# A change to a kernel

A Trainium2 kernel in raw Bass. Each change is traced through the code before it is run; then its result is given, and at the end why.

## The inputs

From the reference program:

~~~python
D_MODEL = 1024
BATCH = 1
SEQ = 512
DEPTH = 2
GRID_W = 64
CTX_LEN = 256
HEAD_DIM = 64
NA_HEADS = 6
NA_DIM = NA_HEADS * HEAD_DIM
NA_ROWS = 8
NA_COLS = 16
NA_QBLOCK = 16
NA_KSPAN = 32
HG_HEADS = 6
HG_DK = 64
HG_DV = 64
HG_DIM = HG_HEADS * HG_DV
HG_CHUNK = 64
CONV_DIM = 256
CONV_WIDTH = 3
MIX_DIM = NA_DIM + HG_DIM + CONV_DIM
N_EXPERTS = 16
EXPERT_DIM = 512
EC_CAPACITY_FACTOR = 2
ROPE_BASE = 10000.0
NORM_EPS = 1e-6
N_MOD = 6
N_A_LAYERS = DEPTH // 2
N_B_LAYERS = DEPTH - N_A_LAYERS
A_HEADS = D_MODEL // (2 * HEAD_DIM)
A_VDIM = 2 * HEAD_DIM
A_QK_WIDTH = A_HEADS * 2 * HEAD_DIM
A_V_WIDTH = A_HEADS * A_VDIM
B_HEADS = D_MODEL // HEAD_DIM
B_WIDTH = B_HEADS * HEAD_DIM
FFN_HIDDEN = 256 * ((8 * D_MODEL // 3 + 255) // 256)
BLOCK_Q = 128
NUM_BUCKETS = 32
MAX_DISTANCE = 128
N_MOD_2 = 9
EPS = 1e-6
_drawn_inputs = setup_inputs
def setup_inputs(seed=0):
    out = dict(first_inputs(seed))
    for name, value in second_inputs(seed + 1).items():
        if name != "x":
            out[name + "_2"] = value
    return out
def setup_inputs(seed=0):
    import zlib
    import numpy as np
    out = dict(_drawn_inputs(seed))
    spreads = {}
    factors = {'na_q_norm': 8.0,
     'na_k_norm': 8.0,
     'na_rpb': 6.395,
     'hg_norm': 3.269,
     'norm_g_2': 7.381,
     'a_lambda_2': 37.638,
     'a_subln_g_2': 25.517,
     'kv_ada_b_2': 7.976,
     'kv_norm_g_2': 8.0,
     'final_g_2': 8.079}
    for name, (base, spread) in spreads.items():
        noise = np.random.default_rng([zlib.crc32(name.encode()), seed]).standard_normal(out[name].shape)
        drawn = base * np.exp(spread * noise) if base else spread * noise
        out[name] = jnp.asarray(drawn.astype(out[name].dtype))
    for name, factor in factors.items():
        out[name] = (out[name] * factor).astype(out[name].dtype)
    return out
~~~

## The kernel

This version passes the check below. Parts that the changes do not touch are left out, as marked.

~~~python
from contextlib import ExitStack
import numpy as np
import concourse.bass as bass
from concourse import mybir
F32 = mybir.dt.float32
I32 = mybir.dt.int32
U32 = mybir.dt.uint32
F32R = mybir.dt.float32r
ALU = mybir.AluOpType
ACT = mybir.ActivationFunctionType
AX = mybir.AxisListType.X
P = 128
D = 1024
KT = D // P
NLAT, NCTX = 512, 256
# ... lines 16 to 20 left out
GRID_W, NA_ROWS, NA_COLS = 64, 8, 16
# ... lines 22 to 31 left out
FT = FFN // P
FT_TILES = -(-FT // KT)
A_HEADS, B_HEADS = 8, 16
# ... lines 35 to 38 left out
TILE = KT * P
# ... lines 40 to 60 left out
PCOL, N_PARAM = param_columns()
# ... lines 62 to 95 left out
def bias_tables(rpb):
# ... lines 97 to 99 left out
    for j, tiles in ((0, (3, 0)), (1, (0, 1)), (3, (2, 3))):
        qc = BLOCK * j + p % BLOCK
        first = np.clip(qc - NA_COLS // 2, 0, GRID_W - NA_COLS)
# ... lines 103 to 135 left out
FIRST = {}
_g = 0
for _name, _count in PLAN:
    FIRST[_name] = _g
# ... lines 140 to 144 left out
class Signal:
    def __init__(self, ctx, nc, name):
        self.sem = ctx.enter_context(nc.semaphore(name))
        self.count = 0
    def reserve(self, n):
        base = self.count
        self.count += n
        return base
def build(nc, wtile, wahead, wmod, wshift, conds, params, consts, rope, onehot, biases, x_in, out, dbg=None, dbg_name="X", upto=99, limit=10 ** 9):
    with ExitStack() as ctx:
        def sb(name, n):
            return ctx.enter_context(nc.sbuf_tensor(name, [P, n], F32))
# ... lines 157 to 160 left out
        X = sb_split("X", KT * NTOK)
        H = sb_split("H", 8192)
        ring = sb_split("ring", SLOTS * TILE)
        PB = sb_split("PB", 23552)
# ... lines 165 to 175 left out
        rb = spare[:, 0:NTOK]
        X_R, H_R, ring_R, PB_R, small_R, spare_R = (nc.alloc_sbuf_tensor_at(f"{name}_r", [P, n], F32R, offset=byte) for name, (byte, n) in (*((x, at_byte[x]) for x in ("X", "H", "ring", "PB", "small", "spare")),))
# ... lines 178 to 181 left out
        x_save = nc.dram_tensor("x_save", (P, KT * NTOK), F32, kind="Internal").ap()
# ... lines 183 to 186 left out
        frow_save = nc.dram_tensor("frow_save", (1, B_HEADS * NLAT), F32, kind="Internal").ap()
        sig = lambda name: Signal(ctx, nc, name)
# ... lines 189 to 229 left out
        tile_normed, tile_high = sig("tile_normed"), sig("tile_high")
        square_ready, square_added, squares_summed = sig("square_ready"), sig("square_added"), sig("squares_summed")
        norm_ready, root_ready = sig("norm_ready"), sig("root_ready")
        kv_saved, kv_loaded = sig("kv_saved"), sig("kv_loaded")
        rel_in, rel_ready, rel_saved, rel_loaded = sig("rel_in"), sig("rel_ready"), sig("rel_saved"), sig("rel_loaded")
        rel_spread, input_added = sig("rel_spread"), sig("input_added")
        lam_ready = sig("lam_ready")
        forget_summed, forget_taken, forget_log, forget_ready = sig("forget_summed"), sig("forget_taken"), sig("forget_log"), sig("forget_ready")
        forget_high, forget_low, forget_kept = sig("forget_high"), sig("forget_low"), sig("forget_kept")
        forget_turned, bias_near, bias_far = sig("forget_turned"), sig("bias_near"), sig("bias_far")
        out_squared, out_scale, out_scaled, out_turned = sig("out_squared"), sig("out_scale"), sig("out_scaled"), sig("out_turned")
        out_bounded = sig("out_bounded")
        expo_ready, decay_ready, cell_ready = sig("expo_ready"), sig("decay_ready"), sig("cell_ready")
        prod_ready, hid_split = sig("prod_ready"), sig("hid_split")
        gate_log, gate_low, gate_key, gate_sig = sig("gate_log"), sig("gate_low"), sig("gate_key"), sig("gate_sig")
        gate_full, scan_ready = sig("gate_full"), sig("scan_ready")
        between_copied, between_cleared = sig("between_copied"), sig("between_cleared")
# ... lines 247 to 252 left out
        pr = lambda name, i=0, n=1: par[:, PCOL[name] + i:PCOL[name] + i + n]
# ... lines 254 to 259 left out
        mcol = lambda which, i: mods[cur[0]][:, 72 * which + i:72 * which + i + 1]
# ... lines 261 to 266 left out
        COND_FFN = Xv[:, 0:4, NLAT:NTOK]
        MOD_FFN = [quarters(spare[:, 0:TILE]), quarters(spare[:, TILE:2 * TILE]), Xv[:, 4:8, NLAT:NTOK]]
# ... lines 269 to 298 left out
        def _(sp):
# ... lines 300 to 303 left out
            def rows(i):
                sp.dma_start(X[:, 2 * i * NTOK:2 * (i + 1) * NTOK], x_in[:, 2 * i * NTOK:2 * (i + 1) * NTOK]).then_inc(x_in_part[i].sem, 16)
            sp.dma_start(PB[:, N_PT * NTOK:N_PT * NTOK + 2 * D], conds[:, 0:2 * D].broadcast_to([P, 2 * D])).then_inc(cond_loaded.sem, 16)
# ... lines 307 to 322 left out
            def refill(i, count):
                for j in range(count):
                    g = j + i * SLOTS
                    sp.wait_ge(tile_used, g - SLOTS + 1)
                    src = wtile[g] if isinstance(g, int) else wtile[bass.ds(g, 1)].rearrange("o p n -> (o p) n")
                    sp.dma_start(slot(j), src).then_inc(loaded[j], 16)
# ... lines 329 to 343 left out
        class Modulation:
            def __init__(self, runs, buffers, crows, steps, ready=0):
                self.jobs = [(MOD_FIRST[name] + i, which, col + i, width) for name, first, n, which, col, width in runs for i in range(first, first + n)]
                self.buffers, self.crows, self.steps, self.ready = buffers, crows, steps, ready
                n, nb = len(self.jobs), len(buffers)
                self.base = [mod_in[b].reserve(16 * len(range(b, n, nb))) for b in range(nb)]
                self.b_used = mod_used.reserve(n)
# ... lines 351 to 367 left out
        def begin(squares):
# ... lines 369 to 379 left out
            def sca(eng):
                eng.dma_start(OH[0:N_BUCKETS + 1, :], onehot[0:N_BUCKETS + 1, :]).then_inc(rel_in.sem, 16)
                eng.wait_ge(cond_loaded.sem, n_cond)
                for i in range(2):
                    row = PB[:, N_PT * NTOK + i * D:N_PT * NTOK + (i + 1) * D]
                    nc.scalar.activation(row, row, ACT.Silu).then_inc(cond_ready.sem, 1)
                eng.wait_ge(params_in.sem, n_par)
                nc.scalar.activation(pr("cond", 0, 16), pr("cond", 0, 16), ACT.Silu).then_inc(cond_columns.sem, 1)
                nc.scalar.preload_act_table_set(LOG_EXP)
                eng.wait_ge(part_ready.sem, step)
                nc.scalar.activation(tiny[:, 12:24], tiny[:, 0:12], ACT.Exp).then_inc(part_used.sem, 1)
# ... lines 391 to 395 left out
            def vec(eng):
# ... lines 397 to 429 left out
        class LoadedSquares:
            banks, on_gpsimd = (6, 7), False
            def __init__(self):
                self.b_ready, self.b_sum = square_ready.reserve(KT), squares_summed.reserve(1)
                self.b_root = root_ready.count
                self.b_saved = cond_saved.reserve(16) + 16
            def sca(self, eng, before_last):
                for k in range(KT):
                    if k % 2 == 0:
                        eng.wait_ge(x_in_part[k // 2].sem, 16)
                    nc.scalar.activation(Hv[:, k, :], Xv[:, k, :], ACT.Square).then_inc(square_ready.sem, 1)
                eng.dma_start(COND_3, conds[:, 2 * D:3 * D].broadcast_to([P, D])).then_inc(cond_loaded.sem, 16)
                before_last(eng)
# ... lines 443 to 488 left out
        WIDE = ((part(H, 0, NTOK), part(X, 0, NTOK)), (part(H_R, 0, NTOK), part(X_R, 0, NTOK)))
        SLIM = ((part(H, 0, NLAT), part(H, KT * NLAT, NLAT)), (part(H_R, 0, NLAT), part(H_R, KT * NLAT, NLAT)))
        OVER = ((part(PB, 0, NLAT), part(PB, KT * NLAT, NLAT)), (part(PB_R, 0, NLAT), part(PB_R, KT * NLAT, NLAT)))
# ... lines 492 to 499 left out
            def __init__(self, updated, with_ctx, buffers, banks=(6, 7), last=(1, 1), by_part=False, freed=None, moved=None, taken=0):
                self.taken = taken
                self.updated, self.buffers, self.banks, self.freed, self.moved = updated, buffers, banks, freed, moved
                self.parts = token_parts(with_ctx)
                self.direct = [KT - last[w] for _, _, w in self.parts]
                order = [(k, w) for w in range(len(self.parts)) for k in range(KT)] if by_part else [(k, w) for k in range(KT) for w in range(len(self.parts))]
                self.order, self.place = order, {x: i for i, x in enumerate(order)}
                self.adds = [(k, w) for k, w in order if 1 <= k < self.direct[w]]
                self.added = {x: i for i, x in enumerate(self.adds)}
                self.b_ready, self.b_added, self.b_sum = square_ready.reserve(len(order)), square_added.reserve(len(self.adds)), squares_summed.reserve(1)
                self.total = [spare[:, 1280 + a:1280 + b] for a, b, w in self.parts]
                self.on_gpsimd = max(self.direct) == 0
            def square(self, k, w):
                return self.buffers[w][k % len(self.buffers[w])]
            def sca(self, eng, before_last):
                nc.scalar.preload_act_table_set(LOG_EXP)
                for k, w in self.order:
                    if k < self.taken:
                        continue
                    if (k, w) == (KT - 1, 0) and not self.on_gpsimd:
                        before_last(eng)
                    self.one(eng, k, w)
# ... lines 522 to 559 left out
        def norm_modulate(weight, shift, scale, with_ctx, squares, split=None, temp=None, saved=None, weights=None, flowing=True, loads=None, emitted=None, awake=True):
# ... lines 561 to 625 left out
        class NextNorm:
            def __init__(self, weight, shift, scale, weights):
                self.weight, self.shift, self.scale, self.weights = weight, shift, scale, weights
                self.ready, self.highs, self.lows = norm_ready.reserve(KT), tile_high.reserve(KT), tile_normed.reserve(KT)
            def vec(self, eng):
                V(eng, nc.vector.scalar_tensor_tensor(coef[:, 0:KT], mods[cur[0]][:, self.scale:self.scale + KT], 1.0, self.weight, ALU.add, ALU.mult))
                for k in range(KT):
                    nc.vector.scalar_tensor_tensor(SLIM_TEMP(k, 0, NLAT), Xv[:, k, 0:NLAT], coef[:, k:k + 1], rb[:, 0:NLAT], ALU.mult, ALU.mult).then_inc(norm_ready.sem, 1)
                for j in range(2):
                    self.weights[1](eng, j)
                for k in range(KT):
                    eng.wait_ge(tile_high.sem, self.highs + k + 1)
                    nc.vector.scalar_tensor_tensor(SLIM[1][1](k, 0, NLAT), SLIM_TEMP(k, 0, NLAT), mcol(0, self.shift + k), SLIM[1][0](k, 0, NLAT).bitcast(F32),
                                                   ALU.add, ALU.subtract).then_inc(tile_normed.sem, 1)
            def sca(self, eng):
                for k in range(KT):
                    eng.wait_ge(norm_ready.sem, self.ready + k + 1)
                    nc.scalar.activation(SLIM[1][0](k, 0, NLAT), SLIM_TEMP(k, 0, NLAT), ACT.Identity, bias=mcol(0, self.shift + k)).then_inc(tile_high.sem, 1)
                for j in range(2):
                    self.weights[0](eng, j)
# ... lines 646 to 648 left out
        SLIM_TEMP = part(H, KT * NLAT, NLAT)
        OVER_TEMP = part(PB, KT * NLAT, NLAT)
        WIDE_TEMP = part(PB, 8 * NTOK, NTOK)
        def first_pair(eng, weights, out, src, parts, normed, order=range(KT), after=None):
            halves = [weights[3](eng, j) for j in range(2)]
            for x, k in enumerate(order):
                eng.wait_ge(tile_high.sem, normed[0] + x + 1)
# ... lines 656 to 661 left out
            for j in range(2):
                for x, k in enumerate(order):
                    if j == 0:
                        eng.wait_ge(tile_normed.sem, normed[1] + x + 1)
# ... lines 666 to 668 left out
        def weight_parts(g0, n, high=lambda j: small_R[:, (j % 2) * TILE:(j % 2 + 1) * TILE], ahead=2, settled=None):
            low = lambda g: ring_R[:, (g % SLOTS) * TILE:(g % SLOTS + 1) * TILE]
            hi0, lo0 = high_ready.reserve(n), low_ready.reserve(n)
            def split_high(eng, j, copy=nc.scalar.copy):
                filled(eng, g0 + j)
                if j >= ahead:
                    eng.wait_ge(tile_used, g0 + j - ahead + 1)
                elif settled is not None:
                    eng.wait_ge(tile_used, settled)
                copy(high(j), slot(g0 + j)).then_inc(high_ready.sem, 1)
            def split_low(eng, j):
                eng.wait_ge(high_ready.sem, hi0 + j + 1)
                nc.vector.tensor_tensor(low(g0 + j), slot(g0 + j), high(j).bitcast(F32), ALU.subtract).then_inc(low_ready.sem, 1)
# ... lines 682 to 691 left out
        def project(name, first, n, src, dest, with_ctx, scale=1.0, weights=None, normed=None, beside=None, form=None, loads=None, inside=None, more=0, early=None, ahead=None):
            g0 = FIRST[name] + first
            form = form or (lambda j: (ACT.Copy, scale))
            both = [form(j)[0] != ACT.Copy for j in range(n)]
            on_dve = [with_ctx[j] and not both[j] for j in range(n)]
# ... lines 697 to 722 left out
            def sca(eng):
                for j in range(0 if weights else 2):
                    split_high(eng, j)
                for j in range(n):
# ... lines 727 to 732 left out
                    eng.wait_ge(tile_used, g0 + j + 1)
# ... lines 734 to 742 left out
            def vec(eng):
                for j in range(0 if weights else 2):
                    split_low(eng, j)
                for j in range(n):
                    if j + 2 < n + more:
                        split_low(eng, j + 2)
                    if on_dve[j]:
                        eng.wait_ge(tile_used, g0 + j + 1)
# ... lines 751 to 761 left out
            def fetch(eng):
                if early is not None:
                    early(eng)
                else:
                    eng.wait_ge(tile_normed.sem, normed[1] + 1)
# ... lines 767 to 769 left out
        def project_rows(name, first, groups, width, src, dest, n_tok, weights, freed, beside=None, inside=None, following=None, ahead=None):
            g0 = FIRST[name] + first
# ... lines 772 to 813 left out
            def sca(eng):
                for j in range(n):
# ... lines 816 to 825 left out
                    if j % 4 == 3:
                        eng.wait_ge(tile_used, g0 + j + 1)
# ... lines 828 to 832 left out
            def vec(eng):
                for j in range(n):
                    if j >= 2:
                        split_low(eng, first + j)
                    if beside is not None and j == 1:
                        beside.magnitude(eng)
                    if beside is not None and j == 4:
                        beside.running(eng)
                    if inside is not None and j in (4, 5, 6):
                        inside.rotate(eng, 2 * j - 8)
                        inside.rotate(eng, 2 * j - 7)
                if following is not None:
                    following.vec(eng)
                if ahead is not None:
# ... lines 847 to 858 stand in the diff
            turned = lambda k: bank[4 + k % 4]
            def ten(eng):
                for k in range(KT if rows else 0):
                    if k >= 4:
                        eng.wait_ge(tile_normed.sem, normed[1] + k - 3)
                    for t in range(4):
                        mm = nc.tensor.transpose(turned(k)[:, t * P:(t + 1) * P], rows[0](k, t), ident)
                    mm.then_inc(out_turned.sem, 1)
                first_pair(eng, weights, lambda j, w: bank[2 * j + w], parts_at, lambda j: parts, normed, order, after)
                for j in range(2, KT):
                    eng.wait_ge(dve_freed.sem, fv + j - 1)
                    for w_part, x_parts in passes(eng, j):
                        last = len(x_parts) == 1
                        for k in range(KT):
                            for x in x_parts:
                                for a, e, w in parts:
                                    mm = nc.tensor.matmul(bank[2 * (j % 2) + w][:, 0:e - a], w_part[:, k * P:(k + 1) * P], parts_at[1][x](k, a, e),
# ... lines 876 to 882 stand in the diff
                        eng.wait_ge(out_turned.sem, bt + k + 1)
                        ins = nc.scalar.activation(parts_at[1][0](k, 0, end), turned(k), ACT.Copy, scale=rows[1])
                    else:
                        ins = nc.scalar.copy(parts_at[1][0](k, 0, end), src[:, k, 0:end])
                    ins.then_inc(tile_high.sem, 1)
                for j in range(2, KT):
# ... lines 889 to 895 stand in the diff
                    high = parts_at[1][0](k, 0, end).bitcast(F32)
                    if rows:
                        ins = nc.vector.scalar_tensor_tensor(parts_at[1][1](k, 0, end), turned(k), rows[1], high, ALU.mult, ALU.subtract)
                    else:
                        ins = nc.vector.tensor_tensor(parts_at[1][1](k, 0, end), src[:, k, 0:end], high, ALU.subtract)
                    ins.then_inc(tile_normed.sem, 1)
                if loaded_x is not None:
                    eng.wait_ge(x_loaded.sem, loaded_x)
                for j in range(KT):
                    if j + 2 < KT:
                        split_low(eng, j + 2)
                    eng.wait_ge(tile_used, g0 + j + 1)
                    for a, e, w in parts:
                        ins = nc.vector.scalar_tensor_tensor(Xv[:, j, a:e], bank[2 * (j % 2) + w][:, 0:e - a], gate(w, j),
# ... lines 910 to 912 left out
        class InputTiles:
            def __init__(self, l, need_ctx, mods_done):
                self.l, self.mods_done = l, mods_done
                self.end = NTOK if need_ctx else NLAT
                self.items = [(T_Q + i, pr("qn", l), token_parts(need_ctx)) for i in range(3)] + [(T_K + i, pr("kn", l), token_parts(True)) for i in range(3)]
                self.n = len(self.items)
                self.b_sq, self.b_sum, self.b_read, self.b_root, self.b_sc = (z.reserve(self.n) for z in (head_squared, head_summed, head_read, head_root, head_scaled))
                self.rope, self.moved, self.conv = rope_loaded.reserve(16) + 16, rope_moved.reserve(128) + 128, conv_moved.reserve(16) + 16
                for z in bias_loaded:
                    z.reserve(16)
                self.turned = head_scaled.reserve(2 * NA_TILES) + NA_TILES
                self.saved = values_moved.reserve(96) + 16
                self.values = self.saved + 80
# ... lines 926 to 939 left out
            def sca(self, eng, j):
                i, odd = divmod(j - 10, 2)
                if odd or not 0 <= i < self.n:
                    return
                work, end = self.work(i), self.items[i][2][-1][1]
                eng.wait_ge(head_summed.sem, self.b_sum + i + 1)
                for a, b, w in self.items[i][2]:
                    ins = nc.scalar.activation(work[:, a:b], bank[4 + w][:, 0:b - a], ACT.Ln, bias=cn("eps", 0, 1), scale=1.0 / DH)
                ins.then_inc(head_read.sem, 1)
                eng.wait_ge(head_read.sem, self.b_read + i + 1)
                nc.scalar.activation(work[:, 0:end], work[:, 0:end], ACT.Exp, scale=-0.5).then_inc(head_root.sem, 1)
            def squares(self, eng, j):
# ... lines 952 to 954 left out
                tile, _, parts = self.items[i]
# ... lines 956 to 964 left out
            def vec(self, eng, j):
                if 6 <= j < 16:
                    self.conv_step(eng, *divmod(j - 6, 5))
                i, odd = divmod(j - 10, 2)
                if odd or not 0 <= i < self.n:
                    return
                tile, weight, parts = self.items[i]
                end = parts[-1][1]
                eng.wait_ge(head_root.sem, self.b_root + i + 1)
                nc.vector.scalar_tensor_tensor(pt(tile, 0, end), pt(tile, 0, end), weight, self.work(i)[:, 0:end], ALU.mult, ALU.mult).then_inc(head_scaled.sem, 1)
            def conv_step(self, eng, i, step):
# ... lines 976 to 978 left out
                parts = token_parts(end == NTOK)
# ... lines 980 to 1036 left out
            def move(self, eng):
                end = self.end
                eng.wait_ge(tile_used, FIRST[f"win_{self.l}"] + N_PT + 8)
# ... lines 1040 to 1043 left out
                if self.l == 0:
                    eng.wait_ge(rel_saved.sem, 16)
                    eng.dma_start(rel_rows, rel_once.broadcast_to([A_HEADS, P, REL_W])).then_inc(rel_spread.sem, 16)
        ROPE = H[:, KT * NTOK:KT * NTOK + 2 * NLAT]
        QK = PB[:, T_Q * NTOK:(T_Q + 6) * NTOK].rearrange("p (k t) -> p k t", k=6)
        TURNED = PB[:, T_CC * NTOK:(T_CC + 4) * NTOK].rearrange("p (k t) -> p k t", k=6)
# ... lines 1050 to 1056 stand in the diff
            b_sr, b_tk = B(scores_ready), B(scores_taken)
            b_mx, b_ex, b_or, b_oc = B(max_ready), B(exp_ready), B(out_ready), B(out_copied)
            sets = lambda u: sc_sets[u % NS]
            rounds = lambda u: [range(r, min(r + 4, 2 * units[u]["nk"] // P)) for r in range(0, 2 * units[u]["nk"] // P, 4)]
            tb = turn_banks
# ... lines 1062 to 1065 left out
            turned = [units[u]["out"] is None for u in range(n)]
# ... lines 1067 to 1128 left out
            def sca(eng):
# ... lines 1130 to 1135 left out
                for u in range(n):
                    for r, tiles in enumerate(rounds(u)):
                        if r % 2 == 0 or odd_on_act:
                            ready, copied_, first = ((probsT_ready, probsT_copied, b_ta + n_a[u]), (hidT_ready, hidT_copied, b_td + n_d[u]))[r % 2]
                            eng.wait_ge(ready.sem, first + r // 2 + 1)
                            if u >= 2:
                                eng.wait_ge(out_ready.sem, b_or + u - 1)
                            nc.scalar.copy(ET[u % 2][:, tiles[0] * P:(tiles[-1] + 1) * P], bank[tb[r % 2]][:, 0:len(tiles) * P]).then_inc(copied_.sem, 1)
                    exponentials(eng, u + 1)
# ... lines 1145 to 1151 stand in the diff
                    outputs[2](eng)
            def maxima(eng, u):
                if u >= n:
                    return
# ... lines 1156 to 1161 left out
                units[u]["pre"](eng, Sv(u), sets(u)).then_inc(scores_taken.sem, 1)
                eng.wait_ge(scores_taken.sem, b_tk + u + 1)
                nc.vector.tensor_reduce(mx(u), Sv(u), AX, ALU.max, negate=True).then_inc(max_ready.sem, 1)
            def vec(eng):
                for u in range(n + 2):
# ... lines 1167 to 1171 left out
                    if u < n:
                        for r, tiles in enumerate(rounds(u)):
                            if r % 2 and not odd_on_act:
# ... lines 1175 to 1177 left out
                                nc.vector.tensor_copy(ET[u % 2][:, tiles[0] * P:(tiles[-1] + 1) * P], bank[tb[1]][:, 0:len(tiles) * P]).then_inc(hidT_copied.sem, 1)
                    if u >= 2:
                        x = u - 2
                        w = units[x]["width"]
                        eng.wait_ge(out_ready.sem, b_or + x + 1)
                        if turned[x]:
                            eng.wait_ge(scale_copied.sem, b_sc + n_t[x] + 1)
                            dst = units[x]["dst"]
                            flat = (lambda ap: ap) if len(dst.shape) == 2 else (lambda ap: ap.rearrange("p (r c) -> p r c", c=BLOCK))
                            ins = nc.vector.tensor_tensor(dst, flat(ob(x)[:, 0:P]), flat(scale(x)), ALU.mult)
                        else:
                            eng.wait_ge(recip_ready.sem, b_rc + x + 1)
                            ins = units[x]["out"](eng, ob(x)[:, 0:2 * w].rearrange("p (m e) -> p m e", m=2), sm(x))
# ... lines 1191 to 1196 stand in the diff
                    outputs[3](eng)
            def run(ready, values=lambda eng: None, moves=None):
                stage(flowing=True, tensor=lambda eng: ten(eng, ready, values), scalar=sca, vector=vec, **(dict(gpsimd=moves) if moves is not None else {}))
            return (lambda eng: scores(eng, 0)), (lambda eng: exponentials(eng, 0)), (lambda eng: maxima(eng, 0)), run
        SN = [PB[:, 2 * NTOK:2 * NTOK + 4 * LOCAL], X[:, 2 * BIAS_PAIR:2 * BIAS_PAIR + 4 * LOCAL]]
        EN = [PB[:, 4 * NTOK:4 * NTOK + 4 * LOCAL], H[:, KT * NTOK:KT * NTOK + 4 * LOCAL]]
# ... lines 1203 to 1210 left out
        def neighbourhood(l):
            units = []
            for pair in range(NA_TILES):
                for j in range(NLAT // P):
# ... lines 1215 to 1221 left out
                    def pre(eng, S, bs, pair=pair, j=j, table=table):
                        if j == 0:
                            eng.wait_ge(bias_loaded[pair].sem, 16 * (l + 1))
# ... lines 1225 to 1234 left out
        def context_attention():
            units = []
# ... lines 1237 to 1247 left out
        def recurrence(l, need_ctx, moved, reload, weights):
# ... lines 1249 to 1254 left out
            NC = TT
# ... lines 1256 to 1285 left out
            order = [[4, 5, 0, 1, 2, 3], [5, 4, 3, 2, 1, 0]]
            units = [(c, v, order[d][v], d, i) for c, (d, i) in enumerate(cells) for v in range(NC)]
# ... lines 1288 to 1305 left out
            normed = tile_high.reserve(KT), tile_normed.reserve(KT)
# ... lines 1307 to 1319 left out
            def ten(eng):
                def scores(u):
# ... lines 1322 to 1326 left out
                    if wanted[u]:
# ... lines 1328 to 1333 left out
                        for m, half in enumerate(halves):
                            lv = levels(c)[m]
                            keys = padded(c) if m == 2 else lv
                            for base in range(0, P, 2 * half):
                                kb, qb = base + half * d, base + half * (1 - d)
                                row, rows = (kb, half) if m < 2 else (base, 2 * half)
# ... lines 1340 to 1365 left out
                def output(u):
# ... lines 1367 to 1404 left out
            def sca(eng):
# ... lines 1406 to 1742 left out
            def __init__(self, l, with_ctx, b_no):
                self.l, self.with_ctx, self.b_no = l, with_ctx, b_no
                self.ntt = TT if with_ctx else NLAT // P
                self.rows = CAP_LAT + (CAP_CTX if with_ctx else 0)
                self.n_tok = 2 * self.ntt
                self.parts = token_parts(with_ctx)
                self.b_rs, self.b_rc = router_summed.reserve(1), router_copied.reserve(len(self.parts))
                self.b_lg, self.b_sh, self.b_ex, self.b_af, self.b_at = (z.reserve(1) for z in (logits_ready, shift_ready, exp_ready, aff_ready, affT_ready))
                self.b_pk, self.b_pt, self.b_ix = (z.reserve(1) for z in (pick_ready, pickT_ready, index_ready))
                self.b_tk, self.b_tc, self.b_ts = tok_ready.reserve(self.n_tok), tok_copied.reserve(self.n_tok), tok_stored.reserve(16 * self.ntt)
                self.logits = bank[0][:, 0:self.ntt * N_EXP].rearrange("p (t e) -> p t e", t=self.ntt)
                self.row_of = picks[0:self.rows, 0:N_EXP].bitcast(U32) if with_ctx else picks[:, 0:N_EXP // 2].bitcast(U32)
# ... lines 1755 to 1792 left out
            def sca(self, eng):
                eng.wait_ge(router_summed.sem, self.b_rs + 1)
                nc.scalar.copy(self.by_expert[:, 0:NLAT], bank[7]).then_inc(router_copied.sem, 1)
                eng.wait_ge(shift_ready.sem, self.b_sh + 1)
                nc.scalar.activation(self.aff[:, 0:self.ntt, :], self.aff[:, 0:self.ntt, :], ACT.Exp).then_inc(exp_ready.sem, 1)
                for u in range(self.n_tok):
                    t, half = divmod(u, 2)
                    eng.wait_ge(tok_ready.sem, self.b_tk + u + 1)
                    nc.scalar.copy(self.HT[:, t, 512 * half:512 * half + 512], bank[self.tok_bank[u % 4]][:, :]).then_inc(tok_copied.sem, 1)
# ... lines 1802 to 2075 left out
        def latent_experts(l, with_ctx, b_no):
# ... lines 2077 to 2178 left out
            def sca(eng):
# ... lines 2180 to 2183 left out
                def put(e):
# ... lines 2185 to 2188 left out
                    for s in range(2):
                        at = slice(M * s, M * s + M)
                        nc.scalar.activation(high[e // 2 % 2][r, 512 * s:512 * s + 512], bank[6 + e % 2][at, :], ACT.Copy, scale=gate_of[at, e:e + 1]).then_inc(mix_high.sem, 1)
# ... lines 2192 to 2202 left out
            def vec(eng):
# ... lines 2204 to 2213 left out
                def add(g, k):
                    eng.wait_ge(mix_summed.sem, b_ms + KT * g + k + 1)
                    nc.vector.scalar_tensor_tensor(Xv[:, k, 0:NLAT], mix_bank(g, k), mcol(0, 40 + k), Xv[:, k, 0:NLAT], ALU.mult, ALU.add).then_inc(mix_added.sem, 1)
# ... lines 2217 to 2231 left out
            def poo(eng):
                def bring(v):
                    for x in range(bounds[v], bounds[v + 1]):
                        eng.dma_start(places[x], wahead[x]).then_inc(ahead_in[v].sem, 16)
                eng.wait_ge(tile_used, g0)
# ... lines 2237 to 2250 left out
        def swiglu_weights(l, s):
            high = [small_R[:, 0:TILE], PB_R[:, 2 * FT * NLAT:2 * FT * NLAT + TILE]]
            first = FIRST[f"ffi_{l}{s}"]
            return weight_parts(first, 2 * FT + KT * FT_TILES, lambda j: high[j % 2], settled=first - (1 if (l, s) != (0, 0) else 0))
        def swiglu(l, s, gate, weights, normed, squares, beside=None, freed=None):
            g0 = FIRST[f"ffi_{l}{s}"]
# ... lines 2257 to 2294 left out
            def sca(eng):
                for p in range(FT):
                    split_high(eng, 2 * p + 2)
                    eng.wait_ge(tile_used, g0 + 2 * p + 1)
                    if p >= 2:
                        eng.wait_ge(hid_split.sem, b_hs + p - 1)
                    nc.scalar.activation(SGF[p % 2], bank[2 * (p % 2)][:, :], ACT.Silu).then_inc(gate_ready.sem, 1)
                    split_high(eng, 2 * p + 3)
                    eng.wait_ge(prod_ready.sem, b_pr + p + 1)
                    nc.scalar.copy(hid(0, p), SGF[p % 2]).then_inc(hid_ready.sem, 1)
                for t in range(2, n_out):
                    split_high(eng, n_in + t)
                    if t >= 5 and t % FT_TILES == 2:
                        squares.early(eng, t // FT_TILES - 1)
            def vec(eng):
                for p in range(FT):
# ... lines 2311 to 2313 left out
                    eng.wait_ge(tile_used, g0 + 2 * p + 2)
# ... lines 2315 to 2337 left out
            def fetch(eng):
                eng.wait_ge(tile_normed.sem, normed[1] + KT)
                beside[0].fetch(eng)
            stage(flowing=True, tensor=ten, scalar=sca, vector=vec, **(dict(gpsimd=fetch) if beside is not None else {}))
        QK2 = lambda i: PB[:, i * NLAT:(i + 1) * NLAT]
        V2 = PB[:, 8192:8192 + 4096].rearrange("p (t n) -> p t n", t=4)
        S3 = [PB[:, 16384 + b * 2 * NLAT:16384 + (b + 1) * 2 * NLAT] for b in range(2)]
        ET3 = [PB[:, 18432 + b * 2 * NLAT:18432 + (b + 1) * 2 * NLAT] for b in range(2)]
        BT2 = PB[:, 20480:20480 + 2048].rearrange("p (h n) -> p h n", h=A_HEADS)
        OTOK = H[:, 0:4096].rearrange("p (j n) -> p j n", j=4)
        SQ = H[:, 4096:4608].rearrange("p (j n) -> p j n", j=4)
        KV = PB[:, 11776:11776 + 8192]
        O4 = PB[:, 4096:8192].rearrange("p (k t) -> p k t", k=KT)
        S4 = [PB[:, 8192 + b * 2 * NLAT:8192 + (b + 1) * 2 * NLAT] for b in range(2)]
        ET4 = [PB[:, 20480 + b * 2 * NLAT:20480 + (b + 1) * 2 * NLAT] for b in range(2)]
# ... lines 2353 to 2358 stand in the diff
            units = []
            for h in range(A_HEADS):
                for j in (range(4) if h % 2 == 0 else range(3, -1, -1)):
                    nk = (j + 1) * P
                    far = max(0, nk - 2 * P)
                    def pre(eng, S, bs, h=h, nk=nk, far=far):
                        if (h, nk) == (0, P):
                            eng.wait_ge(rel_loaded.sem, rel_end)
                        if far:
                            nc.vector.tensor_scalar(S[:, :, 0:far], two_banks(bs, nk)[:, :, 0:far], DH ** -0.5, BT2[:, h, 0:1], ALU.mult, ALU.add)
                        bias = BT2[:, h, 2 * P - (nk - far):2 * P].unsqueeze(1).broadcast_to([P, 2, nk - far])
                        return nc.vector.scalar_tensor_tensor(S[:, :, far:nk], two_banks(bs, nk)[:, :, far:nk], DH ** -0.5, bias, ALU.mult, ALU.add)
# ... lines 2371 to 2382 left out
            tok_rows = lambda h, j: OTOK[:, j, h * P:(h + 1) * P]
            BIG = 2.0 ** 62
            def on_act(eng, u):
# ... lines 2386 to 2408 left out
            def on_dve(eng, u, copied):
# ... lines 2410 to 2428 left out
            def last_on_act(eng):
                squares(eng, A_HEADS - 1)
                roots(eng, GROUPS - 1)
                scaled(eng, A_HEADS - 2)
                scaled(eng, A_HEADS - 1)
# ... lines 2434 to 2443 stand in the diff
            following = next_norm()
            freed = project("kvw", 0, 8, OVER, lambda j, w: KV[:, j * NLAT:(j + 1) * NLAT], no_ctx(8), weights=weights, normed=normed, inside=Forget, more=2)
            project_rows("kvw", 8, 2, 512, OVER, lambda c, t: KV[:, 4096 + t * D + 512 * c:4096 + t * D + 512 * c + 512], 4, weights, freed, Forget, following=following)
            return following
        class Forget:
            high, low = PB_R[:, 20480:20656], PB_R[:, 20736:20912]
            z, t1, t2 = (PB[0:B_HEADS, a:a + NLAT] for a in (20992, 21504, 22016))
# ... lines 2451 to 2456 left out
            def sca(eng, j):
                if j == 2:
                    nc.scalar.copy(Forget.high, pr("fgate_w", 0, 176)).then_inc(forget_high.sem, 1)
            def vec(eng, j):
                if j == 4:
                    eng.wait_ge(forget_high.sem, 1)
                    nc.vector.tensor_tensor(Forget.low, pr("fgate_w", 0, 176), Forget.high.bitcast(F32), ALU.subtract).then_inc(forget_low.sem, 1)
# ... lines 2464 to 2476 left out
            def logarithm(eng):
                eng.wait_ge(forget_taken.sem, 1)
                A(eng, nc.scalar.activation(Forget.t1, Forget.t1, ACT.Exp))
                nc.scalar.activation(Forget.t1, Forget.t1, ACT.Ln, bias=con[0:B_HEADS, CCOL["ones"]:CCOL["ones"] + 1]).then_inc(forget_log.sem, 1)
# ... lines 2481 to 2485 left out
            def turn(eng):
# ... lines 2487 to 2489 left out
                mm.then_inc(forget_turned.sem, 1)
            def keep(eng):
                eng.dma_start(kv_save, KV).then_inc(kv_saved.sem, 16)
                eng.wait_ge(forget_ready.sem, 1)
                eng.dma_start(frow_save.rearrange("o (h t) -> (o h) t", h=B_HEADS), Forget.z).then_inc(kv_saved.sem, 16)
                eng.wait_ge(forget_turned.sem, 1)
                nc.scalar.copy(FQ.rearrange("p j h -> p (j h)"), bank[3][:, 0:4 * B_HEADS]).then_inc(forget_kept.sem, 1)
        def load_shared(eng):
            eng.wait_ge(kv_saved.sem, 32)
            eng.dma_start(KV, kv_save).then_inc(kv_loaded.sem, 16)
            eng.dma_start(FK[0].rearrange("p h k -> p (h k)"), frow_save[:, 0:2 * NLAT].broadcast_to([P, 2 * NLAT])).then_inc(bias_near.sem, 16)
        def load_relative(eng):
            eng.wait_ge(rel_spread.sem, 16)
# ... lines 2503 to 2517 stand in the diff
                            ins = nc.vector.scalar_tensor_tensor(S[:, m, :], row, FQ[:, j, h:h + 1], bank[bs[m]][:, 0:nk], ALU.add, ALU.add)
                        V(eng, ins)
                        causal = cn("causal", 0, P).unsqueeze(1).broadcast_to([P, 2, P])
                        return nc.vector.tensor_tensor(S[:, :, nk - P:nk], S[:, :, nk - P:nk], causal, ALU.add)
                    units.append(dict(
# ... lines 2523 to 2529 stand in the diff
                first_scores(eng)
# ... lines 2531 to 2537 stand in the diff
            need_ctx = l < DEPTH - 1
            cur[0] = l
            if upto <= 1: break
            if l:
                saved = x_saved.reserve(32) + 32
                cond_in = cond_loaded.reserve(16) + 16
                def keep(eng, k, w):
# ... lines 2545 to 2547 left out
                    if w == 1 and k == 7:
                        eng.dma_start(PB[:, N_PT * NTOK:N_PT * NTOK + 3 * D], cond_save.broadcast_to([P, 3 * D])).then_inc(cond_loaded.sem, 16)
# ... lines 2550 to 2554 left out
            normed = norm_modulate(pr("norm1", 8 * l, 8), 0, 8, True, squares, WIDE, WIDE_TEMP, saved if l else None, weights, loads=None if l else squares.loads, awake=l > 0)
# ... lines 2556 to 2568 left out
            freed = project(f"win_{l}", 0, N_PT, WIDE, dest(IN_ORDER), [need_ctx or j not in n_ctx_free for j in range(N_PT)],
                            weights=weights, normed=normed, beside=besides[l], inside=inside, more=2, early=None if l else lambda eng: eng.wait_ge(root_ready.sem, squares.b_root + 1),
                            form=lambda j: (ACT.Silu, 1.0) if j >= T_G else (ACT.Copy, DH ** -0.5 if T_HQ <= j < T_F else 1.0))
            if upto <= 3: break
            first_scores, first_exponentials, first_maxima, attend = attention(neighbourhood(l) + (context_attention() if need_ctx else []), SN, EN, rb[:, 0:256], [(2, 3), (0, 1)], (4, 5), True)
# ... lines 2574 to 2576 left out
            copied = project_rows(f"win_{l}", N_PT, 2, NA_DIM, WIDE, lambda c, t: (VN, VI)[c][:, t, :], TT, weights, freed, None, inside,
                                  ahead=(rotated_scores, first_exponentials, first_maxima))
# ... lines 2579 to 2589 left out
            begun = recurrence(l, need_ctx, inside.conv, lambda eng, l=l: eng.dma_start(X[:, :], x_save if l else x_in).then_inc(x_loaded.sem, 16), weights)
# ... lines 2591 to 2597 left out
        if upto >= 20:
            for l in range(DEPTH):
                cur[0] = l
                if l == 1:
                    following = shared_kv(squares, lambda: NextNorm(pr("norm_g", 24 * l, 8), 0, 8, swiglu_weights(l, 0)))
                    normed, weights = (following.highs, following.lows), following.weights
                else:
                    cond_in = cond_loaded.reserve(64) + 64
                    def restore(eng, k, w):
                        if k < 4:
                            eng.dma_start(Xv[:, k, NLAT:NTOK], cond_save[:, 2 * D + 256 * k:2 * D + 256 * (k + 1)].broadcast_to([P, 256])).then_inc(cond_loaded.sem, 16)
                    weights = swiglu_weights(l, 0)
                    squares = Squares(updated, False, [lines(PB, 5120, KT, NLAT)], (5, 0), (KT, 1), True, lambda eng: updated(eng, 1, 0), restore)
                    normed = norm_modulate(pr("norm_g", 24 * l, 8), 0, 8, False, squares, SLIM, SLIM_TEMP, None, weights)
                first = (Modulation([("mod2_0", 16, 56, 0, 0, 1), ("mod2_1", 0, 24, 1, 0, 1)], MOD_FFN, [COND_FFN], 2 * FT, cond_in),
                         [(0, 1, 16, 56, pr("ada_b", 16, 56)), (1, 1, 0, 24, pr("ada_b", 72, 24))]) if l == 0 else None
                squares = Squares(None, False, SLIM_SQUARES, taken=KT - 1)
                swiglu(l, 0, 16, weights, normed, squares, first, (kv_saved.sem, 32) if l else None)
# ... lines 2616 to 2618 left out
                normed = norm_modulate(pr("norm_g", 24 * l + 8, 8), 24, 32, False, squares, SLIM, SLIM_TEMP, None, weights,
# ... lines 2620 to 2624 left out
                normed = norm_modulate(pr("norm_g", 24 * l + 16, 8), 48, 56, False, squares, SLIM, SLIM_TEMP, None, weights)
# ... lines 2626 to 2662 left out
def expert_tiles(gate, up, down):
    ins = [np.concatenate([row_tiles(g), row_tiles(u)]) for g, u in zip(gate, up)]
    outs = [w.reshape(4, P, TILE) for w in down]
    order = [ins[0]]
# ... lines 2667 to 2669 left out
def lay_out(inputs):
    a = {k: np.asarray(v) for k, v in inputs.items()}
    fam = {}
    for l in range(DEPTH):
# ... lines 2674 to 2678 left out
        if l:
            ahead = np.array([is_ahead(i) for i in range(12 * N_EXP)])
            wahead, fam[f"exp_{l}"] = fam[f"exp_{l}"][ahead], fam[f"exp_{l}"][~ahead]
        fam[f"mod2_{l}"] = turned_tiles(a["ada_w_2"][l])
        for s in range(2):
            order = np.arange(2 * FT).reshape(2, FT).T.ravel()
# ... lines 2685 to 2689 left out
    fam["wo0"], fam["wq"], fam["wo1"] = (feature_tiles(a[n][0]) for n in ("a_w_o_2", "b_w_q_2", "b_w_o_2"))
# ... lines 2691 to 2723 left out
~~~

## The check

Each version is built for the chip and then run in the instruction-level simulator with its race detector on. The run must end, and the outputs must be finite and agree with the reference within bounds. A version can fail by a data race, a semaphore race, a deadlock, NaN or inf, wrong values, a read of memory that it has not written, or a refusal by the build. The simulator fills memory that was never written with NaN and refuses most reads of bytes that still belong to an earlier tile. The race detector takes semaphore waits and drains, with what follows from them, as order. Queue order serves between TensorE's matmuls and transposes, except in the row-tile case below; on another engine it does not order a compute instruction's write after an earlier compute instruction's read, whatever the distance. It also counts as data races, when nothing orders them, two engines on one PSUM bank and 32-partition quadrant, reads included; two matmuls from different row tiles of one tiling mode into one bank and quadrant; and two Pool instructions in which different Q7 cores both read or both write the same 16 partitions, the cores being counted from each operand's start partition. A wait on an engine's compute instruction covers its earlier compute instructions. Most reads of SBUF or PSUM bytes last written under another tensor's name are refused, padding included.

## Change 1, to the kernel above

~~~diff
--- before.py
+++ after.py
@@ -847,12 +847,12 @@
                     ahead[2](eng)
             stage(flowing=True, tensor=ten, scalar=sca, vector=vec, **(dict(gpsimd=inside.fetch) if inside is not None else {}))
             return fa + n_tok * groups
-        def residual(name, src, gate, with_ctx, parts_at, squares, loaded_x=None, rows=None, begun=None):
+        def residual(name, src, gate, with_ctx, parts_at, squares, loaded_x=None, rows=None, begun=None, split=None):
             g0 = FIRST[name]
             fv = dve_freed.reserve(KT)
             squares.updated = lambda eng, k, w: eng.wait_ge(dve_freed.sem, fv + k + 1)
             parts = token_parts(with_ctx)
-            normed, weights, order, after = begun or ((tile_high.reserve(KT), tile_normed.reserve(KT)), weight_parts(g0, KT), range(KT), None)
+            normed, weights, order, after = begun or ((tile_high.reserve(KT), tile_normed.reserve(KT)), split or weight_parts(g0, KT), range(KT), None)
             split_high, split_low, passes, _ = weights
             end = NTOK if with_ctx else NLAT
             bt = out_turned.reserve(KT) if rows else 0
@@ -876,7 +876,7 @@
                                                           start=(not last and k == 0 and x == 0), stop=(last and k == KT - 1))
                     mm.then_inc(tile_used, 1)
             def sca(eng):
-                for j in range(0 if begun else 2):
+                for j in range(0 if begun or split else 2):
                     split_high(eng, j)
                 for k in range(0 if begun else KT):
                     if rows:
@@ -889,7 +889,7 @@
                     split_high(eng, j)
                     squares.early(eng, j - 2)
             def vec(eng):
-                for j in range(0 if begun else 2):
+                for j in range(0 if begun or split else 2):
                     split_low(eng, j)
                 for k in range(0 if begun else KT):
                     eng.wait_ge(tile_high.sem, normed[0] + k + 1)
@@ -1050,7 +1050,7 @@
         QP = [H[:, 7168:7168 + NLAT], H[:, 7680:7680 + NLAT], PB[:, 23040:23040 + NLAT]]
         VP = [PB[:, (T_Q + t) * NTOK:(T_Q + t) * NTOK + NA_DIM] for t in range(3)] + [PB[:, 2 * NTOK + 4 * LOCAL:2 * NTOK + 4 * LOCAL + NA_DIM]]
         BT = [spare[:, 256:256 + BIAS_PAIR], X[:, 0:BIAS_PAIR], X[:, BIAS_PAIR:2 * BIAS_PAIR]]
-        def attention(units, S, ET, stats, sc_sets, turn_banks, odd_on_act=False, outputs=None):
+        def attention(units, S, ET, stats, sc_sets, turn_banks, odd_on_act=False, outputs=None, beside=None):
             n = len(units)
             NS = len(sc_sets)
             B = lambda s, k=n: s.reserve(k)
@@ -1145,7 +1145,11 @@
                     copy_scale(u - 1)
                     if outputs is not None and u >= 3:
                         outputs[0](eng, u - 3)
+                    if beside is not None:
+                        beside.sca(eng, u)
                 copy_scale(n - 1)
+                if beside is not None:
+                    beside.sca(eng, n)
                 if outputs is not None:
                     for u in range(n - 3, n):
                         outputs[0](eng, u)
@@ -1191,6 +1195,8 @@
                         ins.then_inc(out_copied.sem, 1)
                     if outputs is not None and u >= 4:
                         outputs[1](eng, u - 4, b_oc + u - 3)
+                    if beside is not None:
+                        beside.vec(eng, u)
                 if outputs is not None:
                     for u in range(n - 2, n):
                         outputs[1](eng, u, b_oc + u + 1)
@@ -2353,6 +2359,16 @@
         FK = [PB[:, 22528:23552].rearrange("p (h k) -> p h k", h=2), H[:, 0:(B_HEADS - 2) * NLAT].rearrange("p (h k) -> p h k", h=B_HEADS - 2)]
         FQ = X[:, NLAT:NLAT + 4 * B_HEADS].rearrange("p (j h) -> p j h", j=4)
         no_ctx = lambda n: [False] * n
+        class OutputWeights:
+            def __init__(self, name, places, units):
+                high = [PB_R[:, a:a + TILE] for a in places]
+                self.parts, self.first = weight_parts(FIRST[name], KT, lambda j: high[j % 2]), units - 2
+            def sca(self, eng, u):
+                if 0 <= u - self.first < 2:
+                    self.parts[0](eng, u - self.first)
+            def vec(self, eng, u):
+                if 0 <= u - self.first - 1 < 2:
+                    self.parts[1](eng, u - self.first - 1)
         def differential(weights, normed, taken):
             freed = project("qkv", 0, 16, SLIM, lambda j, w: QK2(j), no_ctx(16), weights=weights, normed=normed, more=2)
             rel_end = 16
@@ -2434,10 +2450,11 @@
             def last_on_dve(eng):
                 bounds(eng, GROUPS - 1)
                 factors(eng, GROUPS - 1)
-            *ahead, attend = attention(units, S3, ET3, rb[:, 0:128], [(4, 5), (0, 1)], (2, 3), True, (on_act, on_dve, last_on_act, last_on_dve))
+            output = OutputWeights("wo0", (12288, 13312), len(units))
+            *ahead, attend = attention(units, S3, ET3, rb[:, 0:128], [(4, 5), (0, 1)], (2, 3), True, (on_act, on_dve, last_on_act, last_on_dve), output)
             copied = project_rows("qkv", 16, 2, 512, SLIM, lambda c, t: V2[:, t, 512 * c:512 * c + 512], 4, weights, freed, ahead=ahead)
             attend(lambda eng: eng.wait_ge(act_freed.sem, copied))
-            residual("wo0", None, lambda w, j: mcol(0, 40 + j), False, OVER, taken, rows=(lambda k, t: tok_rows(k, t), pr("subln")))
+            residual("wo0", None, lambda w, j: mcol(0, 40 + j), False, OVER, taken, rows=(lambda k, t: tok_rows(k, t), pr("subln")), split=output.parts)
         def shared_kv(squares, next_norm):
             weights = weight_parts(FIRST["kvw"], 16, settled=FIRST["kvw"] - 1)
             normed = norm_modulate(pr("kv_g", 0, 8), 72, 80, False, squares, OVER, OVER_TEMP, None, weights)
@@ -2503,15 +2520,16 @@
             eng.dma_start(BT2, bass.AP(tensor=rel_rows.tensor, offset=P - 1, ap=[[REL_W - 1, P], [P * REL_W, A_HEADS], [1, 2 * P]])).then_inc(rel_loaded.sem, 16)
         def forgetting(weights, normed, squares):
             def far_rows(eng):
-                eng.dma_start(FK[1].rearrange("p h k -> p (h k)"), frow_save[:, 2 * NLAT:].broadcast_to([P, (B_HEADS - 2) * NLAT])).then_inc(bias_far.sem, 16)
+                for a, b in ((0, 2), (2, B_HEADS - 2)):
+                    eng.dma_start(FK[1][:, a:b, :].rearrange("p h k -> p (h k)"), frow_save[:, (2 + a) * NLAT:(2 + b) * NLAT].broadcast_to([P, (b - a) * NLAT])).then_inc(bias_far.sem, 16)
             V3 = KV[:, 4096:8192].rearrange("p (t n) -> p t n", t=4)
             units = []
             for pair in range(B_HEADS // 2):
                 for j in (range(4) if pair % 2 == 0 else range(3, -1, -1)):
                     nk = (j + 1) * P
                     def pre(eng, S, bs, pair=pair, j=j, nk=nk):
-                        if (pair, j) in ((0, 0), (1, 3)):
-                            eng.wait_ge((bias_near, bias_far)[pair].sem, 16)
+                        if (pair, j) in ((0, 0), (1, 3), (2, 0)):
+                            eng.wait_ge((bias_near, bias_far, bias_far)[pair].sem, 16 * max(pair, 1))
                         for m in range(2):
                             h = 2 * pair + m
                             row = FK[0][:, h, 0:nk] if h < 2 else FK[1][:, h - 2, 0:nk]
@@ -2523,7 +2541,8 @@
                         nk=nk, width=DH, pre=pre, out=None, dst=O4[:, pair, j * P:(j + 1) * P],
                         qk=[(m, 0, nk, QK2(pair)[64 * m:64 * m + 64, j * P:(j + 1) * P], KV[64 * m:64 * m + 64, pair * NLAT:pair * NLAT + nk]) for m in range(2)],
                         pv=lambda m, t, pair=pair: V3[:, t, (2 * pair + m) * DH:(2 * pair + m + 1) * DH]))
-            first_scores, first_exponentials, first_maxima, attend = attention(units, S4, ET4, rb[:, 0:128], [(4, 5), (0, 1)], (2, 3), True)
+            output = OutputWeights("wo1", (22528, 10240), len(units))
+            first_scores, first_exponentials, first_maxima, attend = attention(units, S4, ET4, rb[:, 0:128], [(4, 5), (0, 1)], (2, 3), True, beside=output)
             def shared_scores(eng):
                 eng.wait_ge(act_freed.sem, act_freed.count - 7)
                 eng.wait_ge(kv_loaded.sem, 16)
@@ -2531,7 +2550,7 @@
             freed = project("wq", 0, 8, SLIM, lambda j, w: QK2(j), no_ctx(8), scale=DH ** -0.5, weights=weights, normed=normed,
                             loads=far_rows, ahead=(shared_scores, first_exponentials, first_maxima))
             attend(lambda eng: eng.wait_ge(act_freed.sem, freed[0]))
-            residual("wo1", O4, lambda w, j: mcol(0, 40 + j), False, SLIM, squares)
+            residual("wo1", O4, lambda w, j: mcol(0, 40 + j), False, SLIM, squares, split=output.parts)
         first_squares = LoadedSquares()
         begin(first_squares)
         for l in range(DEPTH):
~~~

### Trace

1. The diff, hunk by hunk.
- `residual` gains `split`, used in place of `weight_parts(g0, KT)`. With it, neither `sca` nor `vec` does the first two splits.
- `attention` gains `beside`: `beside.sca` is called at the end of each ACT trip and once with `n`, and `beside.vec` in each DVE trip.
- `OutputWeights` is new: two 1024-column high places in `PB_R`, with `high_ready` and `low_ready` reserved by `weight_parts`.
- `differential` puts the `wo0` highs at PB 12288 and 13312.
- `far_rows` sends two DMAs in place of one, both on `bias_far`. `pre` now waits at pairs 0, 1 and 2.
- `forgetting` puts the `wo1` highs at PB 22528 and 10240.

2. Are all eight tiles split exactly once? `differential` has 8 heads × 4 = 32 units, so `first` = 30. ACT splits j=0 at u=30 and j=1 at u=31; the closing call with u=32 gives 2 and does nothing. DVE runs `for u in range(n + 2)`: u=31 gives low 0, u=32 gives low 1, and u=33 gives 2, which is skipped. `residual` then does j=2 to 7 as before (`split_high` over `range(2, KT)`, `split_low(eng, j + 2)`). `forgetting` also has 8 × 4 = 32 units, so the trips are the same. The count is complete.

3. Do the semaphore bases keep issue order? `weight_parts` reserves `hi0, lo0` when `OutputWeights` is constructed. The qkv weights, and likewise the wq weights, were reserved earlier since they come in as arguments. In between, `project_rows` uses the `weights` handed to it. Increments for `wo0` on ACT follow those of qkv in program order, so `high_ready` reaches `hi0 + 1` with the first output tile. The numbering holds.

4. Can the early split deadlock? ACT at u=30 calls `filled(eng, g0)`. The slot load needs `tile_used` ≥ `g - SLOTS + 1`, which concerns tiles older than `wo0`; these belong to projections already issued before attention. No output matmul is needed for it. DVE at u=31 waits for `high_ready` from ACT's trip 30. That ACT trip has `exponentials(eng, 31)`, which needs DVE's maximum for unit 31. The line placing `maxima` in `vec` is left out, but `beside.vec` stands at the bottom of the trip, after the score work printed above it. For j ≥ 2, `tile_used` ≥ `g0 + j - 1` is met by tile j-2. No cycle shows.

5. Are 12288 to 14336 free during `differential`? `QK2` takes 0 to 8192, `V2` 8192 to 12288, `S3` 16384 to 18432, `ET3` 18432 to 20480, and `BT2` 20480 to 22528. The residual's `OVER` is 0 to 8192. Nothing overlaps. The swiglu hidden area reaches 22528 (FT = 22, 2 × 22 × 512). Its last readers precede qkv on the TensorE queue, and ACT has waited on qkv matmuls by then. The Trainium skill states that matmuls complete in program order, so those reads are over.

6. Are 22528 to 23552 and 10240 to 11264 free in `forgetting`? `S4` ends at 8192 + 2048 = 10240, and `KV` starts at 11776. `O4` is 4096 to 8192, and `ET4` is 20480 to 22528. So 10240 to 11264 is clear. The other place is `FK[0]`, the near bias read by `FK[0][:, h, 0:nk] if h < 2`, that is, only pair 0 (units 0 to 3). ACT writes it at u=30, after waiting for DVE maxima of units near 30; a wait on a DVE instruction covers earlier ones. The reuse is ordered. The low part lands in `ring_R` as before, and `copy` from a ring slot into an F32R view has the form of the old split.

7. Do the two `far_rows` pieces cover the rows? `FK[1]` holds heads 2 to 15 as indices 0 to 13. Piece (0, 2) takes `frow_save[:, 1024:2048]` into indices 0 and 1. Piece (2, 14) takes 2048 to 8192, which is 12 × 512 = 6144 columns into 12 heads. Shapes and addresses agree, and the union equals the old transfer.

8. Do the waits guard the right pieces? Pair 0 at j=0 waits `bias_near` ≥ 16. Pair 1 is odd, so its first unit is j=3: `bias_far` ≥ 16 × 1 = 16. Pair 2 starts at j=0: `bias_far` ≥ 32. Pair 1 reads `FK[1][:, 0:2]`, so the author means the first 16 to stand for the first piece. Is that so?

9. Both DMAs end in `.then_inc(bias_far.sem, 16)`, issued by consecutive loop trips with no `wait_ge` between. Both are in flight together. The Trainium skill's DMA page says each participating engine posts its own +1 and that two in-flight DMAs sharing a semaphore let a wait pass before the earlier one has landed; it asks for one semaphore per in-flight slot. Being issued first on one queue does not help, since completion there is not FIFO and DMAs are not ordered across the 16 engines. For example, ten increments from piece one and six from piece two make 16 while six engines of piece one are still writing.

10. Does another wait close it before pair 1 reads? DVE before unit 4 has waited on `bias_near`, scores and `out_ready`. None of the printed waits names `bias_far`, and `shared_scores` waits on `kv_loaded` and `act_freed`. The old code had one DMA and one wait at 16, where 16 was the full total. The pair 2 wait at 32 is sound but comes too late for pair 1. For contrast, `kv_saved` takes two DMAs but is waited for at 32 only.

11. Which engine runs `loads` is in left-out lines, but no choice of one issuing engine gives completion order. The wait at 16 out of 32 can thus be met by either piece's increments. If it is met early, the `scalar_tensor_tensor` reading `FK[1][:, 0:2]` also races with the DMA write; that is the consequence of the same ambiguous wait.

12. Weighing: the early weight splits look sound in counts, space and order. The certain defect is the intermediate wait on a semaphore shared by two unordered DMAs, a wait that different increments can meet. It shows in the wait itself on every schedule, whereas an actual overlapping access depends on timing. The forecast is a semaphore race on `bias_far`.

Verdict before the run: it fails with a semaphore race (chance of passing: 9 in 100).

### Result

The version failed with a semaphore race.

~~~text
SemaphoreRace: DVE (I-29732) waits for semaphore $232 bias_far >= 16, which can be met by Activation (I-28664) (incremented it to 16) and also by Activation (I-28665) (incremented it to 32): on hardware the wait may pass after either.
~~~

## Trying a fix

Steps 8 and 9 already found this. DVE's `bias_far` wait at 16, taken for pair 1, can be met by Activation's I-28664 or I-28665, the two `far_rows` pieces; the message also settles the issuing engine. The second piece's increments must follow the first's, which a wait between the two issues supplies without another semaphore.

~~~diff
--- before.py
+++ after.py
@@ -2522,4 +2522,6 @@
             def far_rows(eng):
                 for a, b in ((0, 2), (2, B_HEADS - 2)):
+                    if a:
+                        eng.wait_ge(bias_far.sem, 16)
                     eng.dma_start(FK[1][:, a:b, :].rearrange("p h k -> p (h k)"), frow_save[:, (2 + a) * NLAT:(2 + b) * NLAT].broadcast_to([P, (b - a) * NLAT])).then_inc(bias_far.sem, 16)
             V3 = KV[:, 4096:8192].rearrange("p (t n) -> p t n", t=4)
~~~

The second piece is issued only after the first has posted all 16, so its increments follow those that DVE's wait at 16 counts, and 32 remains the full total. Activation now waits for its own earlier transfer, which needs nothing further from Activation, so no cycle arises. The split transfer and early weight splits remain. The remaining risk is a second fault in the new high places or in a left-out line, hidden by the first message. Chance of passing: 85 in 100.

The patched version passed the check.

The pass confirms that a wait between the two issues closes the fault: 16 can now come from the first piece alone, though the patched version was not run on a chip. The patch adds more order than needed. The two pieces no longer overlap, and Activation stands at the wait, which a second semaphore would have spared. The split transfer and the early weight splits stay; the run tested neither alone.

## Why change 1 failed

For a wait for at least a count of DMA increments, an increment that it did not count is safe only when it is ordered after the wait or after the increments that the wait counted. The checker's message applies this rule, and the Trainium skill's DMA page gives the ground: completion is not FIFO per issuer. Before the change one DMA made 16 the full total.

On a chip, passing early could also give wrong values, since the bias rows of heads 2 and 3 may not have landed.

The trace in hindsight. Step 9 decided it, with step 8 supplying the wait at 16 of 32.

Steps 4 and 6 rest partly on left-out lines: where `maxima` is called, and what `exponentials` waits for. Step 11 left the issuer of `loads` open; the message settles it as Activation. The patched version keeps the early weight splits and passed, so steps 2 to 6 met no objection under this check.

To carry over. When one DMA is split into pieces that keep a single semaphore, check each wait for a value below the full total: that value shows that the first piece has landed only where the later piece's increments are ordered after all of the first's, or after that wait itself.
